# A change to a kernel

A Trainium2 kernel in raw Bass. Each change is traced through the code before it is run; then its result is given, and at the end why.

## The inputs

From the reference program:

~~~python
D_MODEL = 1024
BATCH = 1
SEQ = 256
DEPTH = 2
GRID_W = 64
CTX_LEN = 256
HEAD_DIM = 64
ATTN_WIDTH = D_MODEL // 2
N_Q_HEADS = ATTN_WIDTH // HEAD_DIM
N_KV_HEADS = N_Q_HEADS // 4
GQA_GROUP = N_Q_HEADS // N_KV_HEADS
KV_WIDTH = N_KV_HEADS * HEAD_DIM
POOL_WINDOWS = (2, 4, 8, 16)
N_POOL_GROUPS = len(POOL_WINDOWS)
POOL_WIDTH = D_MODEL // 4
POOL_GROUP = POOL_WIDTH // N_POOL_GROUPS
N_FOURIER_GROUPS = 4
FOURIER_WIDTH = D_MODEL // 4
FOURIER_GROUP = FOURIER_WIDTH // N_FOURIER_GROUPS
MIX_WIDTH = ATTN_WIDTH + POOL_WIDTH + FOURIER_WIDTH
Q_END = ATTN_WIDTH
K_END = Q_END + KV_WIDTH
KV_END = K_END + KV_WIDTH
POOL_END = KV_END + POOL_WIDTH
IN_WIDTH = POOL_END + FOURIER_WIDTH
D_FF = -(-8 * D_MODEL // (3 * 256)) * 256
Q_BLOCK = 128
ROPE_THETA = 10000.0
EPS = 1e-6
CONV_WIDTH = 512
CONV_K = 31
N_HEADS = 8
QK_DIM = 64
V_DIM = 2 * QK_DIM
ATTN_WIDTH_2 = N_HEADS * V_DIM
QK_COLS = N_HEADS * 2 * QK_DIM
D_FF_2 = 4 * D_MODEL
ROPE_BASE = 10000.0
CONV_OFF = 0
def setup_inputs(seed=0):
    out = dict(first_inputs(seed))
    for name, value in second_inputs(seed + 1).items():
        if name != "x":
            out[name + "_2"] = value
    return out
def setup_inputs(seed=0):
    import zlib
    import numpy as np
    out = dict(_drawn_inputs(seed))
    spreads = {}
    factors = {'b_ada': 2.813,
     'g_mix': 5.12,
     'g_ffn': 3.017,
     'q_gain': 8.0,
     'k_gain': 8.0,
     'pool_scale': 7.207,
     'norm1_g_2': 8.0,
     'b_gate_2': 64.0,
     'q_norm_g_2': 28.929,
     'k_norm_g_2': 25.067,
     'lam_q_2': 3.752,
     'lam_k_2': 3.771,
     'attn_norm_g_2': 64.0,
     'b_dw_2': 64.0,
     'conv_ln_g_2': 64.0,
     'conv_ln_b_2': 64.0,
     'norm2_g_2': 6.733}
    for name, (base, spread) in spreads.items():
        noise = np.random.default_rng([zlib.crc32(name.encode()), seed]).standard_normal(out[name].shape)
        drawn = base * np.exp(spread * noise) if base else spread * noise
        out[name] = __import__('jax').numpy.asarray(drawn.astype(out[name].dtype))
    for name, factor in factors.items():
        out[name] = (out[name] * factor).astype(out[name].dtype)
    return out
~~~

## The kernel

This version passes the check below. Parts that the changes do not touch are left out, as marked.

~~~python
from contextlib import ExitStack
import numpy as np
import concourse.bass as bass
from concourse import mybir
P = 128
F32 = mybir.dt.float32
F32R = mybir.dt.float32r
ALU = mybir.AluOpType
ACT = mybir.ActivationFunctionType
AX_X = mybir.AxisListType.X
D = 1024
KD = D // P
NX = 256
NT = 512
HD = 64
FF1 = 2816
FF2 = 4096
CONV_K = 31
PAD = CONV_K // 2
EPS = 1e-6
GRID_W = 64
WINDOWS = (2, 4, 8, 16)
PPAD = 8
RAW = 4
HL = 4
AHEAD = 3
UNIT = 1024
ADA_BANKS = 3
LAYERS = 4
LAM_INIT = [0.8 - 0.6 * float(np.exp(-0.3 * i)) for i in range(2)]
class Step:
    by_k = False
    def __init__(self, kind=None, i=None, number=None, layer=None, src=None, k0=None, nk=None, n=None, role=None, m=None,
                 gain=None, func=None, dst=None, dst_free=None, other=None, free=None, gate=None, wk0=None, tile=None,
                 k=None, ready=None, mat=None, q=None, slot=None, slot_free=None, norm_done=None, block=None, item=None,
                 bank=None, half=None, which=None, stream=None, what=None, idx=None, h=None, j=None, glu=None, ev=None,
                 first=None, qslot=None, kslot=None, vslot=None, c0=None, keys=None, steps=None, units=None,
                 blocks=None, place=None, total=None, psum=None, sq=None, r=None, made=None,
                 ox=None, todo=None):
        self.kind, self.i, self.number, self.layer, self.src, self.k0 = kind, i, number, layer, src, k0
        self.nk, self.n, self.role, self.m, self.gain, self.func = nk, n, role, m, gain, func
        self.dst, self.dst_free, self.other, self.free, self.gate, self.wk0 = dst, dst_free, other, free, gate, wk0
        self.tile, self.k, self.ready, self.mat, self.q, self.slot = tile, k, ready, mat, q, slot
# ... lines 44 to 46 left out
        self.c0, self.keys, self.steps, self.units, self.blocks, self.place = c0, keys, steps, units, blocks, place
        self.todo = todo
        self.total, self.psum, self.sq, self.r, self.made, self.ox = total, psum, sq, r, made, ox
VEC = {}
def _columns():
    at = 0
    for layer in range(LAYERS):
        first = layer < 2
        names = [("b_ada", 48), ("g1", 8), ("g2", 8), ("qg", 1), ("kg", 1)]
        names += [("pscale", 2)] if first else [("b_gate", 16), ("og", 1), ("b_dw", 4), ("ln_g", 4), ("ln_b", 4), ("w_dw", 4 * CONV_K)]
        for name, n in names:
            VEC[layer, name] = (at, at + n)
            at += n
    return at
NVEC = _columns()
def hidden_groups(layer):
    n = (FF1 if layer < 2 else FF2) // P
    return [list(range(a, min(a + 8, n))) for a in range(0, n, 8)]
def plan():
    steps, raw, blocks = [], [], []
# ... lines 67 to 70 left out
    def signal(name, n=1):
        c[name] = c.get(name, 0) + n
        return name, c[name]
    def take(resource, slots, release):
        n = used.get(resource, 0)
        used[resource] = n + 1
        slot = n % slots
        before = last.get((resource, slot))
        last[resource, slot] = release
        return slot, before
    def use_aux(s):
        s.aux_value = signal("aux_read")[1]
        s.aux_free = ("aux_read", s.aux_value - 1)
        s.rd = after("aux_read")
    def step(kind, **kw):
        s = Step(kind=kind, i=counts.get(kind, 0), **kw)
        counts[kind] = s.i + 1
        steps.append(s)
        return s
    def after(name):
        return name, c.get(name, 0)
    def wb(layer, mat, m, src, k0, nk, n, role, **kw):
        w = len(blocks)
        s = step("wb", number=w, layer=layer, src=src, k0=k0, nk=nk, n=n, role=role, m=m, **kw)
        blocks.append((mat, m, kw.get("wk0", 0), nk))
        s.src_ready = after("act_ready" if src == "act" else "mix_ready")
        release = {"q": "out_act", "v": "out_act", "pool": "out_act", "sg": "out_act", "sig": "out_act"}.get(role, "out_dve")
        rel = signal(release)
        s.out, s.out_free = take("out", 2, rel)
        s.rel = rel
        s.mate = None
        return s
    def together(a, b):
        a.mate, b.mate = b, a
    def finish_mix(s, n=1):
        s.mix = signal("mix_ready", n)
    def qk_block(layer, mat, m, n, gain, sq="sq"):
        s = wb(layer, mat, m, "act", 0, KD, n, "q", gain=gain, sq=sq)
        s.sq_free = last.get((sq, 0))
        s.qg, s.qg_free = take("qg", 2, None)
        return s
    def rstd(k, n, ready, mat="ones", sq="sq", q=None):
        s = step("rstd", k=k, n=n, ready=ready, mat=mat, sq=sq, q=q)
        use_aux(s)
        s.y_free = last.get(("y", 0))
        s.ms_free = after("rstd_done")
        if q:
            s.block = q.layer // 2
            s.turned = signal("turn_ready")
            s.pt, s.pt_free = take("pt", 2 if s.block == 0 else 1, signal("turn_read"))
        return s
    def newton(r):
        s = step("newton", r=r, n=r.n)
        r.done = signal("rstd_done")
        last[r.sq, 0] = r.done
        return r
    def qk_norm(q):
        return rstd(HD, q.n, q.rel, "heads", sq=q.sq, q=q)
    def qk_finish(r, dst, slot, dst_free, between=lambda: None):
        q = r.q
        step("turn", q=q, block=q.layer // 2)
        between()
        newton(r)
        s = step("rope", q=q, n=q.n, dst=dst, slot=slot, dst_free=dst_free, norm_done=r.done, block=q.layer // 2)
        s.done = signal("qk_ready")
        last["qg", q.qg] = s.done
        last["y", 0] = s.done
        return s
    def scores(item):
        item.sc = signal("score_exp")
        _, item.sc_free = take("sc", 1, item.sc)
        item.e, item.e_free = take("e", 2, None)
        item.s_done = signal("scores_done")
        last["qT", item.qslot] = item.s_done
        item.number = step("S", item=item).i
    def normalize(item):
        item.p_ready = signal("p_ready")
        step("N", item=item)
    def turn_probs(item):
        s = step("T", item=item)
        s.pt = []
        for h in range(2 if item.first else 1):
            ev = signal("pt_read")
            pt, free = take("pt", 2 if item.first else 1, ev)
            pts, pts_free = take("pts", 2, None)
            s.pt.append(Step(bank=pt, free=free, ev=ev, slot=pts, slot_free=pts_free))
        last["e", item.e] = s.pt[-1].ev
        item.pt = s.pt
    def values(item):
        s = step("PV", item=item)
        item.pv_done = signal("pv_done")
        for p in item.pt:
            last["pts", p.slot] = item.pv_done
        s.pv_free = last.get(("pv", 0))
    def outputs(item):
        s = step("O", item=item)
        if item.first:
            s.hi = signal("lin_hi")
        else:
            s.o_free = last.get(("o", item.oslot))
        last["pv", 0] = signal("mix_ready") if item.first else signal("o_ready")
        item.o_done = last["pv", 0]
# ... lines 173 to 189 left out
    before = None
    def attend_last():
        nonlocal before
        turn_probs(before)
        values(before)
        outputs(before)
        before = None
    def transpose(src, made, v_slot, v_free):
        s = step("tt", src=src, n=made.n, ready=made.rel, slot=v_slot, slot_free=v_free)
        s.ev = signal("pt_read")
        s.pt, s.pt_free = take("pt", 2 if made.layer < 2 else 1, s.ev)
        last[src, 0] = s.ev
        return s
    def ada(layer, bank, half, k, psum="sc"):
        s = step("ada", layer=layer, bank=bank, half=half, k=k, psum=psum)
        s.used = signal("ada_used")
        raw.append(("ada", s))
        if (half, k) == (0, 0):
            s.sc_free = last.get(("sc", 0)) if psum == "sc" else last.get(("pt", 1))
        if (half, k) == (1, KD - 1):
            s.mods = signal("mods_read")
            last[("sc", 0) if psum == "sc" else ("pt", 1)] = s.mods
            signal("mods_ready")
        return s
    def ada_list(layer, banks=range(ADA_BANKS)):
        return [(layer, b, h, k) for b in banks for h in range(2) for k in range(KD)]
    def norm_square(m, n, ready):
        s = step("nacc", m=m, n=n, ready=ready)
        s.sq_done = signal("square_done")
        if m:
            s.acc = signal("square_added")
            s.qg, s.qg_free = take("qg", 2, s.acc)
        else:
            s.sq_free = last.get(("sq", 0))
        return s
    def norm(layer, which, n, fill=(), r=None):
# ... lines 226 to 238 left out
        return s
    def resid(layer, mat, m, k0, nk, n, gate, squares=False, **kw):
        s = wb(layer, mat, m, "mix", k0, nk, n, "resid", gate=gate, **kw)
        s.mods = ("mods_ready", layer * ADA_BANKS + (2 if gate == 16 else 3))
        return s
    def spread(main, fill):
        n = len(main)
        done = 0
        for j, f in enumerate(main):
            f()
            upto = (j + 1) * len(fill) // n
            for g in fill[done:upto]:
                g()
            done = upto
# ... lines 253 to 280 left out
        def down(g, m):
            def go():
                k0 = groups[g][0]
                s = resid(layer, "w_down", m, 0, len(groups[g]), n, 40, wk0=k0)
                s.by_k = True
                if m == KD - 1:
                    state["down_end"] = len(blocks)
                if g == len(groups) - 1 and next_n:
                    norm_square(m, next_n, s.rel)
            return go
# ... lines 291 to 302 left out
    def q_items(first, qslot, kslot, vslot, tile, context, ready):
        out = []
        for stream in range(2 if context else 1):
            for qt in range(2):
                c0 = stream * NX + qt * P
                keys = (NX, NT) if stream else (0, NT)
                out.append(Step(first=first, qslot=qslot, kslot=kslot, vslot=vslot, tile=tile, c0=c0,
                                           keys=keys, ready=ready))
        return out
    def layer_first(layer, ada_head=(), gap=(), r=None):
        both = layer == 0
        n = NT if both else NX
        norm(layer, 1, NT, r=r)
# ... lines 316 to 319 left out
        def block(name, *args):
            def go():
                held[name] = qk_block(layer, *args) if name[0] in "kq" else w(*args[:-1], **args[-1])
            return go
        def turn_norm(name):
            def go():
                held[name, "r"] = qk_norm(held[name])
            return go
        def finish(name, dst, slot):
            def go():
                held[name, "done"] = qk_finish(held[name, "r"], dst, slot, last.get((dst, slot))).done
            return go
        four = [None, None]
        def four_block(i):
            def go():
                four[i] = w("w_fr", i, n, "v", dst="ff", dst_free=last.get(("ff", 0)))
            return go
        def four_transpose(i):
            def go():
                four[i].t = transpose("ff", four[i], ("ft", 0), last.get(("ft", 0)))
            return go
        def four_tokens(i, stream):
            def go():
                s = step("dft", stream=stream, ready=four[i].t.ev, free=last.get(("uc", 0)) if stream == 0 else None)
                use_aux(s)
                last["ft", 0] = s.rd
                four[i].u = s.rd
            return go
        def four_channels(i):
            def go():
                s = step("dfc", n=n, ready=four[i].u, free=last.get(("fd", 0)))
                use_aux(s)
                last["uc", 0] = s.rd
                four[i].f = s.rd
            return go
        made = {}
        def mix_linear(kind, i):
            def go():
                s = step("lin", what=kind, idx=i, n=n, ready=four[i].f if kind == "w_four" else made["windows"].done)
                s.layer = layer
                use_aux(s)
                s.hf, s.hf_free = take("lf", 1, None)
                s.hi = signal("lin_hi")
                s.tile = (4 if kind == "w_pool" else 6) + i
                if kind == "w_pool":
                    last["pd", 0] = s.rd
                else:
                    last["fd", 0] = s.rd
                made[kind, i] = s
            return go
        def mix_low(kind, i):
            def go():
                s = step("linlo", made=made[kind, i])
                finish_mix(s)
                last["lf", 0] = s.mix
            return go
        def pool_block(i):
            def go():
                made["pool", i] = w("w_pl", i, n, "pool", dst_free=last.get(("pu", 0)))
            return go
        def windows():
            pw = step("windows", n=n, ready=made["pool", 1].rel, free=last.get(("pd", 0)))
            pw.done = signal("windows_done")
            last["pu", 0] = pw.done
            made["windows"] = pw
        def v_turn():
            held["vt"] = transpose("vf", held["v"], ("v", 0), last.get(("v", 0))).ev
# ... lines 387 to 414 left out
        norm(layer, 2, n, [lambda a=a: ada(*a) for a in gap])
    def layer_second(layer, ada_head=(), first=(), gap=()):
        both = layer == 2
        n = NT if both else NX
        norm(layer, 1, NT, [lambda a=a: ada(*a, psum="pt") for a in first])
# ... lines 420 to 423 left out
        def conv_taps(count):
            todo = []
            for _ in range(count):
                t = min(range(len(glu)), key=lambda t: (taps_done[t], t))
                if taps_done[t] == CONV_K:
                    break
                before_it = tap_value[t]
                tap_value[t] = signal("tap_done")[1]
                todo.append((t, taps_done[t], before_it))
                taps_done[t] += 1
            if todo:
                step("tap", todo=todo, n=n, layer=layer, glu=[g.rel for g in glu])
        def taps_due(slots, per_head):
            left = 4 * CONV_K - sum(taps_done)
            return left if slots == 1 else max(0, -(-(left - 2 * 3 * slots // per_head) // slots))
# ... lines 439 to 448 left out
        def conv_mean():
            s = step("lnm", n=n, layer=layer)
            s.sum = signal("ln_sum")
            s.taps = after("tap_done")
            use_aux(s)
            state["mean"] = s
        def conv_centre():
            s = step("lnc", n=n, made=state["mean"])
            s.sqs = signal("ln_sq", 4)
            state["centred"] = s
        def conv_squares():
            s = step("lnv", n=n, made=state["centred"])
            state["var"] = signal("ln_sum")
        def conv_rstd():
            state["r"] = rstd(512, n, state["var"], sq="z")
        def conv_scale():
            r = newton(state["r"])
            s = step("lnx", n=n, layer=layer, norm_done=r.done)
            s.x0 = c.get("ln_x", 0)
            signal("ln_x", 4)
            s.h0 = c.get("ln_h", 0)
            signal("ln_h", 4)
            finish_mix(s, 4)
            last["y", 0] = s.mix
        def gate(tile):
            g = w("w_gt", tile, n, "sig", tile=tile)
            g.qg, g.qg_free = take("qg", 2, None)
            return g
        def product(g, mat, m, k0, nk, role):
            y = wb(layer, mat, m, "mix", k0, nk, n, role, other=g)
            if role == "yattn":
                y.done = signal("s_done")
            last["qg", g.qg] = y.rel
            return y
        held = {}
        def head_work(h):
            def k_block():
                held["k", h] = qk_block(layer, "w_k", h, NT, "kg", sq="sqo")
            def v_block():
                held["v", h] = w("w_v", h, NT, "v", dst="vf", dst_free=last.get(("vf", 0)))
            def q_block():
                held["q", h] = qk_block(layer, "w_q", h, n, "qg")
            def k_norm():
                held["k", h] = qk_norm(held["k", h])
            def q_norm():
                held["q", h] = qk_norm(held["q", h])
            def k_done():
                held["kr", h] = qk_finish(held["k", h], "kT", h % 2, last.get(("kT", h % 2)), lambda: conv_taps(3))
            def v_turn():
                held["vt", h] = transpose("vf", held["v", h], ("v", h % 2), last.get(("v", h % 2)))
            def q_done():
                held["qr", h] = qk_finish(held["q", h], "qT", h % 2, last.get(("qT", h % 2)), lambda: conv_taps(3))
            return [q_block, k_block, q_norm, q_done, v_block, k_norm, k_done, v_turn]
        def out_norm(h):
            def square():
                s = step("osq", n=n, slot=h % 2)
                s.ready = held["o", h]
                s.sq_free = last.get(("sq", 0))
                s.done = signal("o_squared")
                held["os", h] = s.done
            def total():
                held["or", h] = rstd(P, n, held["os", h])
            def scale():
                r = newton(held["or", h])
                s = step("ox", n=n, h=h, norm_done=r.done, layer=layer, slot=h % 2)
                s.x = signal("ox_ready")
                s.hi = signal("ox_hi")
                last["y", 0] = s.x
                s.mix_free = None if h < 4 else ("wb_done", state["yconv_end"])
                held["ox", h] = s
            def low():
                s = step("oxlo", ox=held["ox", h])
                finish_mix(s)
                last["o", h % 2] = s.mix
            return [square, total, scale, low]
        def gated_conv(m):
            def go():
                product(gate(m), "w_conv_out", m, 4, 4, "yconv")
                state["yconv_end"] = len(blocks)
            return go
# ... lines 529 to 537 left out
            def mark(h=h):
                held["o", h - 1] = after("o_ready")
# ... lines 540 to 602 left out
        norm(layer, 2, n, [lambda a=a: ada(*a, psum="pt") for a in gap])
# ... lines 604 to 622 left out
    def split_upto(n):
        nonlocal w_at
        while w_at < min(n, len(blocks)):
            stream.append(("w", w_at))
            w_at += 1
# ... lines 628 to 638 left out
    place = {}
# ... lines 640 to 645 left out
    return Step(steps=steps, units=units, blocks=blocks, place=place, total=c)
PLAN = plan()
def build(nc, xin, ctx2, vec, cvec, lamv, wsmall, const, stream, out):
    plan_ = PLAN
    steps, blocks, place = plan_.steps, plan_.blocks, plan_.place
    raw_entries = [e for e in plan_.units if e[0] != "ctx2"]
    with ExitStack() as ctx:
        def sb(name, shape, dt=F32):
            return ctx.enter_context(nc.sbuf_tensor(name, shape, dt))
        def bank(name):
            return ctx.enter_context(nc.psum_tensor(name, [P, 512], F32))
# ... lines 657 to 661 left out
        raw = sb("raw", [P, RAW, UNIT])
        w_hi = sb("w_hi", [P, HL, UNIT], F32R)
        w_lo = sb("w_lo", [P, HL, UNIT], F32R)
# ... lines 665 to 695 left out
        at = [0]
        def part(n):
            at[0] += n
            return consts[:, at[0] - n:at[0]]
# ... lines 700 to 704 left out
        chan_c, chan_s = part(HD), part(HD)
        inv = part(2 * NX).rearrange("p (i t) -> p i t", i=2)
        row = NX + 2 * PAD
        z_pad = stage[:, 0:8 * row].rearrange("p (t s n) -> p t s n", t=4, s=2)
        z_sum = stage[:, 8 * row:8 * row + 4 * NT].rearrange("p (t n) -> p t n", t=4)
        z_sq = stage[:, 0:4 * NT].rearrange("p (t n) -> p t n", t=4)
        merged = stage[:, 0:KD * NT].rearrange("p (m n) -> p m n", m=KD)
        prow = NX + 2 * PPAD
        p_in = stage[:, 0:4 * prow].rearrange("p (i s n) -> p i s n", i=2, s=2)
        p_out = stage[:, 1088:2112].rearrange("p (i n) -> p i n", i=2)
        f_in = stage[:, 2112:2624]
        f_tok = stage[:, 2624:3136].rearrange("p (t n) -> p t n", t=4)
        f_dft = stage[:, 3136:4160].rearrange("p (c n) -> p c n", c=2)
        p_sum = [stage[:, 4160:4704].rearrange("p (s n) -> p s n", s=2),
                 stage[:, 4704:5248].rearrange("p (s n) -> p s n", s=2)]
        f_chan = o_t
        spare = dft.rearrange("p j n -> p (j n)")
        sq_o = spare[:, 0:NT]
        squares_of = {"sq": sq, "sqo": sq_o, "z": z_sq[:, 0, :]}
        o_rows = [o_t[:, :], spare[:, NT:2 * NT]]
        ada_turn = stage[:, 4336:4848]
        def col(layer, name, j=0, n=1):
            a = VEC[layer, name][0] + j
            return vecs[:, a:a + n]
        names = """wb_done out_act out_dve hi_ready lo_ready ada_used mods_read mods_ready square_done square_added
            aux_ready aux_read guess_ready rstd_done xn_ready xh_ready act_ready qk_ready windows_done pt_ready pt_read
            scores_done max_ready score_exp p_ready pv_done mix_ready lin_hi hid_hi relu_done tap_done o_ready
            o_squared ox_ready ox_hi ln_sum ln_sq ln_x ln_h s_done ln_done vec_in cond_in x_in const_in ctx2_in small_in stored
            silu_ready turn_ready turn_read dve_seq act_seq pool_seq bank_zero lam_ready sum_exp""".split()
        S = {n: ctx.enter_context(nc.semaphore(n)) for n in names}
        landed = [ctx.enter_context(nc.semaphore(f"landed{j}")) for j in range(RAW)]
        block = ctx.enter_context(nc.Block())
        def wait(eng, what):
            if what is not None and what[1] > 0:
                eng.wait_ge(S[what[0]], what[1])
        def wait_landed(eng, r):
            eng.wait_ge(landed[r % RAW], 16 * (r // RAW + 1))
        def halves(n):
            return range(n // NX)
        last_block = len(blocks)
        @block.sync
        def _(sp):
            sp.dma_start(cv[:, :, :, :], cvec).then_inc(S["cond_in"], 16)
            sp.dma_start(vecs[:, :], vec).then_inc(S["vec_in"], 16)
            sp.dma_start(lam_in[:, :, :], lamv).then_inc(S["vec_in"], 16)
            r = 0
            offset = 0
            for kind, what in plan_.units:
                if kind == "ctx2":
                    wait(sp, what)
                    sp.dma_start(x[:, :, NX:NT], ctx2).then_inc(S["ctx2_in"], 16)
                    continue
                if r == RAW:
                    sp.dma_start(x[:, :, :], xin).then_inc(S["x_in"], 16)
                    sp.dma_start(consts[:, 0:5 * P], const[:, 0:5 * P]).then_inc(S["const_in"], 16)
                if r == 16:
                    sp.dma_start(consts[:, 5 * P:], const[:, 5 * P:]).then_inc(S["const_in"], 16)
                    sp.dma_start(small[:, :, :], wsmall).then_inc(S["small_in"], 16)
                if r >= RAW:
                    before = raw_entries[r - RAW]
                    if before[0] == "w":
                        sp.wait_ge(S["lo_ready"], before[1] + 1)
                    else:
                        sp.wait_ge(S["ada_used"], before[1].used[1])
                n = UNIT if kind == "ada" else blocks[what][3] * P
                src = stream[offset:offset + P * n].rearrange("(p n) -> p n", p=P)
                sp.dma_start(raw[:, r % RAW, 0:n], src).then_inc(landed[r % RAW], 16)
                offset += P * n
                r += 1
            for s in steps[-KD:]:
                wait(sp, s.rel)
                sp.dma_start(out[s.m * P:(s.m + 1) * P, :], x[:, s.m, 0:NX]).then_inc(S["stored"], 16)
            sp.wait_ge(S["stored"], 16 * KD)
        @block.tensor
        def _(pe):
            seen = {"act": 0, "mix": 0}
            def need(src, name, value):
                if value > seen[src]:
                    seen[src] = value
                    pe.wait_ge(S[name], value)
            for s in steps:
                if s.kind == "lam":
                    pe.wait_ge(S["const_in"], 16)
                    pe.wait_ge(S["lam_ready"], 1)
                    nc.tensor.matmul(pvb[:, 0:4], ones[0:HD, :], lam_prod[:, :], start=True, stop=True).then_inc(S["lam_ready"], 1)
                elif s.kind == "ada":
                    if (s.half, s.k) == (0, 0):
                        wait(pe, s.sc_free)
                        if s.i == 0:
                            pe.wait_ge(S["bank_zero"], 1)
                            pe.wait_ge(S["silu_ready"], 1)
                    wait_landed(pe, s.r)
                    ada_bank = scb[0] if s.psum == "sc" else ptb[1]
                    u = raw[:, s.r % RAW, :].rearrange("p (m q j) -> p q m j", q=4, j=32)
                    for q in range(4):
                        ins = nc.tensor.matmul(ada_bank[32 * q:32 * q + 2, s.half * NX:(s.half + 1) * NX],
                                               cv[:, s.layer // 2, s.k, :], u[:, q], start=(s.k == 0), stop=(s.k == KD - 1))
                    ins.then_inc(S["ada_used"], 1)
                elif s.kind == "wb" and (s.mate is None or s.number < s.mate.number):
                    hi, lo = (act_hi, act_lo) if s.src == "act" else (mix_hi, mix_lo)
                    group = [s] if s.mate is None else [s, s.mate]
                    for g in group:
                        wait(pe, g.out_free)
                    pe.wait_ge(S["lo_ready"], group[-1].number + 1)
                    name, ready = s.src_ready
                    in_order = s.src == "act" or s.by_k
                    for k in range(s.nk):
                        need(s.src, name, ready - s.nk + k + 1 if in_order else ready)
                        xh = hi[:, s.k0 + k, 0:s.n]
                        xl = lo[:, s.k0 + k, 0:s.n]
                        for g in group:
                            assert g.n <= s.n and g.nk == s.nk
                            ps = outb[g.out][:, 0:g.n]
                            wl = w_lo[:, g.number % HL, k * P:(k + 1) * P]
                            wh = w_hi[:, g.number % HL, k * P:(k + 1) * P]
                            nc.tensor.matmul(ps, wl, xh, start=(k == 0), stop=False)
                            nc.tensor.matmul(ps, wh, xl, start=False, stop=False)
                            ins = nc.tensor.matmul(ps, wh, xh, start=False, stop=(k == s.nk - 1))
                            if k == s.nk - 1:
                                ins.then_inc(S["wb_done"], 1)
                elif s.kind == "rstd":
                    wait(pe, s.ready)
                    wait(pe, s.aux_free)
                    m = heads if s.mat == "heads" else ones
                    squares = squares_of[s.sq]
                    nc.tensor.matmul(aux[:, 0:s.n], m, squares[:, 0:s.n], start=True, stop=True).then_inc(S["aux_ready"], 1)
                    if s.q:
                        wait(pe, s.pt_free)
# ... lines 833 to 904 left out
        def _(act):
            chain = [0]
            tables = [None]
            def exp_tables():
                if tables[0] != "exp":
                    nc.scalar.preload_act_table_set("natural_log_exp_and_others")
                    tables[0] = "exp"
            def link(ins):
                chain[0] += 1
                ins.then_inc(S["act_seq"], 1)
                act.wait_ge(S["act_seq"], chain[0])
            def split_hi(number):
                if number >= last_block:
                    return
                wait_landed(act, place[number])
                if number >= HL:
                    act.wait_ge(S["wb_done"], number - HL + 1)
                n = blocks[number][3] * P
                nc.scalar.copy(w_hi[:, number % HL, 0:n], raw[:, place[number] % RAW, 0:n]).then_inc(S["hi_ready"], 1)
            held = []
            def hidden_hi():
                if held:
                    s = held.pop()
                    act.wait_ge(S["out_dve"], s.rel[1])
                    wait(act, s.mix_free)
                    nc.scalar.copy(mix_hi[:, s.j, 0:s.n], e_t[:, 2 + s.hf, 0:s.n]).then_inc(S["hid_hi"], 1)
# ... lines 931 to 933 left out
            for s in steps:
# ... lines 935 to 940 left out
                elif s.kind == "wb":
# ... lines 942 to 944 left out
                    if s.role == "q":
                        wait(act, s.sq_free)
                        wait(act, s.qg_free)
                        act.wait_ge(S["wb_done"], s.number + 1)
                        nc.scalar.activation(squares_of[s.sq][:, 0:s.n], ps, ACT.Square)
                        nc.scalar.activation(qg[:, s.qg, 0:s.n], ps, ACT.Copy, scale=col(s.layer, s.gain)).then_inc(S["out_act"], 1)
                    elif s.role == "v":
                        wait(act, s.dst_free)
                        act.wait_ge(S["wb_done"], s.number + 1)
                        dst = vf if s.dst == "vf" else f_in
                        nc.scalar.copy(dst[:, 0:s.n], ps).then_inc(S["out_act"], 1)
                    elif s.role == "pool":
                        wait(act, s.dst_free)
                        act.wait_ge(S["wb_done"], s.number + 1)
                        nc.scalar.copy(p_in[:, s.m, 0:s.n // NX, PPAD:PPAD + NX],
                                       ps.rearrange("p (s n) -> p s n", n=NX)).then_inc(S["out_act"], 1)
                    elif s.role == "sg":
                        wait(act, s.qg_free)
                        act.wait_ge(S["wb_done"], s.number + 1)
                        tables[0] = None
                        nc.scalar.activation(e_t[:, s.qg, 0:s.n], ps, s.func).then_inc(S["out_act"], 1)
                    elif s.role == "sig":
                        wait(act, s.qg_free)
                        act.wait_ge(S["wb_done"], s.number + 1)
                        tables[0] = None
                        nc.scalar.activation(qg[:, s.qg, 0:s.n], ps, ACT.Sigmoid, bias=col(s.layer, "b_gate", s.tile))\
                            .then_inc(S["out_act"], 1)
                    elif s.role == "hid":
                        held.append(s)
                    elif s.role == "sqr":
                        wait(act, s.sg_free)
                        act.wait_ge(S["wb_done"], s.number + 1)
                        nc.scalar.activation(e_t[:, s.sg, 0:s.n], ps, ACT.Relu).then_inc(S["relu_done"], 1)
                        held.append(s)
                elif s.kind == "nacc":
# ... lines 980 to 985 left out
                    if s.m:
                        wait(act, s.qg_free)
                        nc.scalar.activation(qg[:, s.qg, 0:s.n], x[:, s.m, 0:s.n], ACT.Square).then_inc(S["square_done"], 1)
                    else:
                        wait(act, s.sq_free)
                        nc.scalar.activation(sq[:, 0:s.n], x[:, s.m, 0:s.n], ACT.Square).then_inc(S["square_done"], 1)
                elif s.kind == "rstd":
                    wait(act, s.y_free)
# ... lines 994 to 1060 left out
                    nc.scalar.activation(mix_hi[:, s.h, 0:s.n], o_rows[s.slot][:, 0:s.n], ACT.Copy, scale=col(s.layer, "og")).then_inc(S["ox_hi"], 1)
                elif s.kind == "lnc":
                    act.wait_ge(S["aux_read"], s.made.aux_value)
                    for t in range(4):
                        nc.scalar.activation(z_sq[:, t, 0:s.n], z_sum[:, t, 0:s.n], ACT.Square).then_inc(S["ln_sq"], 1)
                elif s.kind == "lnx":
                    for t in range(4):
                        act.wait_ge(S["ln_x"], s.x0 + t + 1)
                        b = z_sq[:, t, 0:s.n]
                        tables[0] = None
                        link(nc.scalar.activation(b, b, ACT.Silu, scale=col(s.layer, "ln_g", t), bias=col(s.layer, "ln_b", t)))
                        nc.scalar.copy(mix_hi[:, 4 + t, 0:s.n], b).then_inc(S["ln_h"], 1)
                elif s.kind == "merge":
                    wait(act, s.s_done)
                    wait(act, s.act_free)
                    for m in range(KD):
                        nc.scalar.copy(act_hi[:, m, 0:s.n], merged[:, m, 0:s.n]).then_inc(S["xh_ready"], 1)
        @block.gpsimd
        def _(pool):
            chain = [0]
            def link(ins):
                chain[0] += 1
                ins.then_inc(S["pool_seq"], 1)
                pool.wait_ge(S["pool_seq"], chain[0])
            for s in steps:
                if s.kind != "windows":
                    continue
                ns = s.n // NX
                pool.wait_ge(S["const_in"], 32)
                wait(pool, s.ready)
                for i in range(2):
                    u = p_in[:, i, 0:ns, :]
                    a, b = p_sum[0][:, 0:ns, :], p_sum[1][:, 0:ns, :]
                    link(nc.gpsimd.tensor_tensor(a[:, :, 1:prow], u[:, :, 0:prow - 1], u[:, :, 1:prow], ALU.add))
                    link(nc.gpsimd.tensor_tensor(b[:, :, 2:prow - 1], a[:, :, 1:prow - 2], a[:, :, 3:prow], ALU.add))
                    top, bottom = a, b
                    if i == 1:
                        link(nc.gpsimd.tensor_tensor(a[:, :, 4:prow - 3], b[:, :, 2:prow - 5], b[:, :, 6:prow - 1], ALU.add))
                        link(nc.gpsimd.tensor_tensor(b[:, :, 8:prow - 7], a[:, :, 4:prow - 11], a[:, :, 12:prow - 3], ALU.add))
                    for g, t in enumerate((top, bottom)):
                        rows = slice(HD * g, HD * g + HD)
                        for h in range(ns):
                            dst = p_out[rows, i, h * NX:(h + 1) * NX]
                            link(nc.gpsimd.tensor_tensor(dst, t[rows, h, PPAD:PPAD + NX], inv[rows, i, :], ALU.mult))
                            ins = nc.gpsimd.tensor_tensor(dst, dst, u[rows, h, PPAD:PPAD + NX], ALU.subtract)
                            if (i, g, h) == (1, 1, ns - 1):
                                ins.then_inc(S["windows_done"], 1)
                            else:
                                link(ins)
        @block.vector
        def _(dve):
            chain = [0]
            held = []
            def link(ins):
                chain[0] += 1
                ins.then_inc(S["dve_seq"], 1)
                dve.wait_ge(S["dve_seq"], chain[0])
            def split_lo(number):
                if number >= last_block:
                    return
                dve.wait_ge(S["hi_ready"], number + 1)
                n = blocks[number][3] * P
                nc.vector.tensor_tensor(w_lo[:, number % HL, 0:n], raw[:, place[number] % RAW, 0:n],
                                        w_hi[:, number % HL, 0:n].bitcast(F32), ALU.subtract).then_inc(S["lo_ready"], 1)
            due = []
            def split_due(s=None):
                if due:
                    split_lo(due.pop())
                if s is None:
                    return
                if s.layer in (1, 3) and s.role in ("q", "v", "pool", "glu", "sig", "yconv", "yattn"):
                    due.append(s.number + AHEAD)
                else:
                    split_lo(s.number + AHEAD)
            def hidden_lo():
                if held:
                    s = held.pop()
                    dve.wait_ge(S["hid_hi"], s.hi[1])
                    nc.vector.tensor_tensor(mix_lo[:, s.j, 0:s.n], e_t[:, 2 + s.hf, 0:s.n],
                                            mix_hi[:, s.j, 0:s.n].bitcast(F32), ALU.subtract).then_inc(S["mix_ready"], 1)
            nc.vector.memset(scb[0][:, :], 0.0).then_inc(S["bank_zero"], 1)
            nc.vector.memset(eps[:, :], EPS).then_inc(S["bank_zero"], 1)
            nc.vector.memset(stage[:, 0:4 * prow], 0.0)
            dve.wait_ge(S["vec_in"], 32)
            nc.vector.tensor_tensor(lam_prod[:, :], lam_in[:, 0, :], lam_in[:, 1, :], ALU.mult).then_inc(S["lam_ready"], 1)
            for j in range(2):
                og = col(2 + j, "og")
                nc.vector.tensor_scalar(og, og, 1.0 - LAM_INIT[j], None, ALU.mult)
            for s in steps:
                if s.kind == "lam":
                    dve.wait_ge(S["lam_ready"], 3)
# ... lines 1152 to 1158 left out
                if s.kind == "ada" and (s.half, s.k) == (1, KD - 1):
                    dve.wait_ge(S["ada_used"], s.used[1])
                    tr = p_t[:, :, :, :].rearrange("p a b c -> p (a b c)")[:, 0:512] if s.psum == "sc" else ada_turn
                    nc.vector.transpose(tr, (scb[0] if s.psum == "sc" else ptb[1])[:, :]).then_inc(S["mods_read"], 1)
                    dve.wait_ge(S["mods_read"], s.mods[1])
                    b0 = 16 * s.bank
                    md = mods[:, s.layer, b0:b0 + 16, :]
                    bias = col(s.layer, "b_ada", b0, 16).rearrange("p (m o) -> p m o", o=1).to_broadcast([P, 16, 2])
                    link(nc.vector.tensor_tensor(md, tr.rearrange("p (m j) -> p m j", j=32)[:, :, 0:2], bias, ALU.add))
                    if s.bank == 1:
                        nc.vector.tensor_copy(md[:, 0:1, 0:1], md[:, 0:1, 0:1]).then_inc(S["mods_ready"], 1)
                    else:
                        m0 = 8 if s.bank == 0 else 32
                        g = col(s.layer, "g1" if s.bank == 0 else "g2", 0, 8).rearrange("p (m o) -> p m o", o=1).to_broadcast([P, 8, 2])
                        sc = mods[:, s.layer, m0:m0 + 8, :]
                        nc.vector.scalar_tensor_tensor(out=sc, in0=sc, scalar=1.0, in1=g, op0=ALU.add, op1=ALU.mult)\
                            .then_inc(S["mods_ready"], 1)
                elif s.kind == "wb":
                    ps = outb[s.out][:, 0:s.n]
# ... lines 1178 to 1180 left out
                    if s.role == "hid":
                        dve.wait_ge(S["out_act"], s.other.rel[1])
                        wait(dve, s.hf_free)
                        dve.wait_ge(S["wb_done"], s.number + 1)
                        nc.vector.tensor_tensor(e_t[:, 2 + s.hf, 0:s.n], e_t[:, s.other.qg, 0:s.n], ps, ALU.mult).then_inc(S["out_dve"], 1)
                        hidden_lo()
                        split_due(s)
                        held.append(s)
                    elif s.role == "sqr":
                        dve.wait_ge(S["relu_done"], s.relu[1])
                        wait(dve, s.hf_free)
                        nc.vector.tensor_tensor(e_t[:, 2 + s.hf, 0:s.n], e_t[:, s.sg, 0:s.n], ps, ALU.mult).then_inc(S["out_dve"], 1)
                        hidden_lo()
                        split_due(s)
                        held.append(s)
                    elif s.role == "glu":
                        if s.m == 0:
                            for c0 in (0, PAD + NX):
                                link(nc.vector.memset(z_pad[:, :, :, c0:c0 + PAD], 0.0))
                        dve.wait_ge(S["out_act"], s.other.rel[1])
                        dve.wait_ge(S["wb_done"], s.number + 1)
                        nc.vector.tensor_tensor(z_pad[:, s.m, 0:s.n // NX, PAD:PAD + NX],
                                                e_t[:, s.other.qg, 0:s.n].rearrange("p (s n) -> p s n", n=NX),
                                                ps.rearrange("p (s n) -> p s n", n=NX), ALU.mult).then_inc(S["out_dve"], 1)
                    elif s.role == "resid":
                        wait(dve, s.mods)
                        dve.wait_ge(S["wb_done"], s.number + 1)
                        for h in halves(s.n):
                            cols = slice(h * NX, (h + 1) * NX)
                            ins = nc.vector.scalar_tensor_tensor(
                                out=x[:, s.m, cols], in0=ps[:, cols], scalar=mods[:, s.layer, s.gate + s.m, h:h + 1],
                                in1=x[:, s.m, cols], op0=ALU.mult, op1=ALU.add)
                        ins.then_inc(S["out_dve"], 1)
                    elif s.role == "yconv":
                        dve.wait_ge(S["out_act"], s.other.rel[1])
                        dve.wait_ge(S["wb_done"], s.number + 1)
                        nc.vector.tensor_tensor(merged[:, s.m, 0:s.n], qg[:, s.other.qg, 0:s.n], ps, ALU.mult).then_inc(S["out_dve"], 1)
                    elif s.role == "yattn":
                        dve.wait_ge(S["out_act"], s.other.rel[1])
                        dve.wait_ge(S["wb_done"], s.number + 1)
                        if s.m > 1:
                            dve.wait_ge(S["s_done"], s.done[1] - 2)
                        t = e_t[:, 2 + s.m % 2, 0:s.n]
                        nc.vector.tensor_tensor(t, qg[:, s.other.qg, 0:s.n], ps, ALU.mult).then_inc(S["out_dve"], 1)
                        dve.wait_ge(S["out_dve"], s.rel[1])
                        nc.vector.tensor_tensor(merged[:, s.m, 0:s.n], merged[:, s.m, 0:s.n], t, ALU.add).then_inc(S["s_done"], 1)
                elif s.kind == "nacc" and s.m:
                    dve.wait_ge(S["square_done"], s.sq_done[1])
                    if s.acc[1] > 1:
                        dve.wait_ge(S["square_added"], s.acc[1] - 1)
                    nc.vector.tensor_tensor(sq[:, 0:s.n], sq[:, 0:s.n], qg[:, s.qg, 0:s.n], ALU.add).then_inc(S["square_added"], 1)
                elif s.kind == "rstd":
                    if s.q:
# ... lines 1234 to 1240 left out
                elif s.kind == "nx":
                    dve.wait_ge(S["rstd_done"], s.norm_done[1])
                    def xn(m):
                        nc.vector.tensor_tensor(e_t[:, m % 2, 0:s.n], x[:, m, 0:s.n], rs[:, 0:s.n], ALU.mult).then_inc(S["xn_ready"], 1)
                    def lo(m):
                        dve.wait_ge(S["xh_ready"], s.h0 + m + 1)
                        if m % 2:
                            link(nc.vector.tensor_copy(act_hi[:, m, 0:s.n], e_t[:, m % 2, 0:s.n]))
                        nc.vector.tensor_tensor(act_lo[:, m, 0:s.n], e_t[:, m % 2, 0:s.n], act_hi[:, m, 0:s.n].bitcast(F32),
                                                ALU.subtract).then_inc(S["act_ready"], 1)
                    xn(0)
                    for m in range(1, KD):
# ... lines 1253 to 1282 left out
                elif s.kind == "linlo":
                    made = s.made
                    dve.wait_ge(S["lin_hi"], made.hi[1])
                    nc.vector.tensor_tensor(mix_lo[:, made.tile, 0:made.n], vf[:, 0:made.n], mix_hi[:, made.tile, 0:made.n].bitcast(F32),
                                            ALU.subtract).then_inc(S["mix_ready"], 1)
                elif s.kind == "S":
                    it = s.item
# ... lines 1290 to 1309 left out
                elif s.kind == "O":
# ... lines 1311 to 1313 left out
                    if it.first:
                        dve.wait_ge(S["lin_hi"], s.hi[1])
                        nc.vector.tensor_tensor(mix_lo[:, it.tile, cols], pvb[:, 0:P], mix_hi[:, it.tile, cols].bitcast(F32),
                                                ALU.subtract).then_inc(S["mix_ready"], 1)
                    else:
                        wait(dve, s.o_free)
# ... lines 1320 to 1331 left out
                elif s.kind == "tap":
                    for t, j, before in s.todo:
# ... lines 1334 to 1340 left out
                        else:
                            dve.wait_ge(S["tap_done"], before)
                            nc.vector.scalar_tensor_tensor(out=dst, in0=src, scalar=w, in1=dst, op0=ALU.mult, op1=ALU.add)\
                                .then_inc(S["tap_done"], 1)
# ... lines 1345 to 1366 left out
                elif s.kind == "lnx":
                    dve.wait_ge(S["rstd_done"], s.norm_done[1])
                    def zn(t):
                        nc.vector.tensor_tensor(z_sq[:, t, 0:s.n], z_sum[:, t, 0:s.n], rs[:, 0:s.n], ALU.mult).then_inc(S["ln_x"], 1)
                    def zlo(t):
                        dve.wait_ge(S["ln_h"], s.h0 + t + 1)
                        nc.vector.tensor_tensor(mix_lo[:, 4 + t, 0:s.n], z_sq[:, t, 0:s.n],
                                                mix_hi[:, 4 + t, 0:s.n].bitcast(F32), ALU.subtract).then_inc(S["mix_ready"], 1)
                    zn(0)
                    for t in range(1, 4):
# ... lines 1377 to 1379 left out
                elif s.kind == "merge":
                    for m in range(KD):
                        dve.wait_ge(S["xh_ready"], s.h0 + m + 1)
                        nc.vector.tensor_tensor(act_lo[:, m, 0:s.n], merged[:, m, 0:s.n], act_hi[:, m, 0:s.n].bitcast(F32),
                                                ALU.subtract).then_inc(S["act_ready"], 1)
def weight_block(inputs, layer_of, mat, m, k0, nk):
    first = layer_of < 2
    i = layer_of % 2
# ... lines 1388 to 1393 left out
        elif mat in ("w_k", "w_v", "w_pl", "w_fr"):
# ... lines 1395 to 1407 left out
        at = {"w_ca": 0, "w_cg": 512, "w_q": 1024, "w_k": 2048, "w_v": 3072, "w_gt": 4096}
        if mat in at:
# ... lines 1410 to 1419 left out
    for kind, what in PLAN.units:
# ... lines 1421 to 1429 left out
def constants():
# ... lines 1431 to 1448 left out
    both = np.concatenate([np.cos(turn), np.sin(turn)], axis=1)
# ... lines 1450 to 1453 left out
    parts += [np.tile(np.cos(turn) * scale, (2, 1)), np.tile(-np.sin(turn) * scale, (2, 1))]
# ... lines 1455 to 1458 left out
    parts.append(np.repeat(counts, HD, axis=0).reshape(2, P, NX).transpose(1, 0, 2).reshape(P, -1))
    return np.ascontiguousarray(np.concatenate([a.astype(f) for a in parts], axis=1))
def pack_vectors(inputs):
    out = np.zeros((P, NVEC), np.float32)
    def put(layer, name, a):
        c0, c1 = VEC[layer, name]
        out[:, c0:c1] = a
    for layer in range(LAYERS):
        i = layer % 2
        tiles = lambda a: a.reshape(-1, P).T
        if layer < 2:
# ... lines 1470 to 1472 left out
            put(layer, "qg", np.tile(inputs["q_gain"][i], 2)[:, None])
            put(layer, "kg", np.tile(inputs["k_gain"][i], 2)[:, None])
            put(layer, "pscale", tiles(inputs["pool_scale"][i]))
        else:
# ... lines 1477 to 1479 left out
            put(layer, "qg", np.tile(inputs["q_norm_g_2"][i], 2)[:, None])
            put(layer, "kg", np.tile(inputs["k_norm_g_2"][i], 2)[:, None])
# ... lines 1482 to 1504 left out
def kernel(**inputs):
    import concourse.bacc as bacc
    from concourse.bass_utils import run_bass_kernel_spmd
    inputs = {k: np.asarray(v) for k, v in inputs.items()}
    arrays = layouts(inputs)
    nc = bacc.Bacc("TRN2", target_bir_lowering=False, num_devices=1)
    aps = [nc.dram_tensor(n, a.shape, mybir.dt.from_np(a.dtype), kind="ExternalInput").ap() for n, a in arrays.items()]
    out = nc.dram_tensor("out", (D, NX), F32, kind="ExternalOutput").ap()
    build(nc, *aps, out)
    r = run_bass_kernel_spmd(nc, [arrays], core_ids=[0])
    return np.ascontiguousarray(r.results[0]["out"].T)[None]
~~~

## The check

Each version is built for the chip and then run in the instruction-level simulator with its race detector on. The run must end, and the outputs must be finite and agree with the reference within bounds. A version can fail by a data race, a semaphore race, a deadlock, NaN or inf, wrong values, a read of memory that it has not written, or a refusal by the build. The simulator fills memory that was never written with NaN and refuses most reads of bytes that still belong to an earlier tile. The race detector takes semaphore waits and drains, with what follows from them, as order. Queue order serves between TensorE's matmuls and transposes, except in the row-tile case below; on another engine it does not order a compute instruction's write after an earlier compute instruction's read, whatever the distance. It also counts as data races, when nothing orders them, two engines on one PSUM bank and 32-partition quadrant, reads included; two matmuls from different row tiles of one tiling mode into one bank and quadrant; and two Pool instructions in which different Q7 cores both read or both write the same 16 partitions, the cores being counted from each operand's start partition. A wait on an engine's compute instruction covers its earlier compute instructions. Most reads of SBUF or PSUM bytes last written under another tensor's name are refused, padding included.

## Change 1, to the kernel above

~~~diff
--- before.py
+++ after.py
@@ -726,7 +726,7 @@
         def col(layer, name, j=0, n=1):
             a = VEC[layer, name][0] + j
             return vecs[:, a:a + n]
-        names = """wb_done out_act out_dve hi_ready lo_ready ada_used mods_read mods_ready square_done square_added
+        names = """wb_done out_act out_dve hi_ready lo_dve lo_pool ada_used mods_read mods_ready square_done square_added
             aux_ready aux_read guess_ready rstd_done xn_ready xh_ready act_ready qk_ready windows_done pt_ready pt_read
             scores_done max_ready score_exp p_ready pv_done mix_ready lin_hi hid_hi relu_done tap_done o_ready
             o_squared ox_ready ox_hi ln_sum ln_sq ln_x ln_h s_done ln_done vec_in cond_in x_in const_in ctx2_in small_in stored
@@ -742,6 +742,19 @@
         def halves(n):
             return range(n // NX)
         last_block = len(blocks)
+        lo_by, lo_at = [], []
+        lo_count = {"lo_dve": 0, "lo_pool": 0}
+        for s in steps:
+            if s.kind == "wb":
+                mat = blocks[s.number][0]
+                near_windows = s.layer < 2 and mat in ("w_k", "w_v", "w_pl", "w_fr", "w_q")
+                on_dve = near_windows or s.number < AHEAD or (s.layer % 2 == 1 and s.number % 2 == 0)
+                name = "lo_dve" if on_dve else "lo_pool"
+                lo_count[name] += 1
+                lo_by.append(name)
+                lo_at.append(lo_count[name])
+        def wait_lo(eng, number):
+            eng.wait_ge(S[lo_by[number]], lo_at[number])
         @block.sync
         def _(sp):
             sp.dma_start(cv[:, :, :, :], cvec).then_inc(S["cond_in"], 16)
@@ -763,7 +776,7 @@
                 if r >= RAW:
                     before = raw_entries[r - RAW]
                     if before[0] == "w":
-                        sp.wait_ge(S["lo_ready"], before[1] + 1)
+                        wait_lo(sp, before[1])
                     else:
                         sp.wait_ge(S["ada_used"], before[1].used[1])
                 n = UNIT if kind == "ada" else blocks[what][3] * P
@@ -805,7 +818,8 @@
                     group = [s] if s.mate is None else [s, s.mate]
                     for g in group:
                         wait(pe, g.out_free)
-                    pe.wait_ge(S["lo_ready"], group[-1].number + 1)
+                    for g in group:
+                        wait_lo(pe, g.number)
                     name, ready = s.src_ready
                     in_order = s.src == "act" or s.by_k
                     for k in range(s.nk):
@@ -1082,7 +1096,16 @@
                 chain[0] += 1
                 ins.then_inc(S["pool_seq"], 1)
                 pool.wait_ge(S["pool_seq"], chain[0])
+            def split_lo(number):
+                if number >= last_block or lo_by[number] != "lo_pool":
+                    return
+                pool.wait_ge(S["hi_ready"], number + 1)
+                n = blocks[number][3] * P
+                nc.gpsimd.tensor_tensor(w_lo[:, number % HL, 0:n], raw[:, place[number] % RAW, 0:n],
+                                        w_hi[:, number % HL, 0:n].bitcast(F32), ALU.subtract).then_inc(S["lo_pool"], 1)
             for s in steps:
+                if s.kind == "wb":
+                    split_lo(s.number + AHEAD)
                 if s.kind != "windows":
                     continue
                 ns = s.n // NX
@@ -1107,6 +1130,7 @@
                                 ins.then_inc(S["windows_done"], 1)
                             else:
                                 link(ins)
+                pool.wait_ge(S["windows_done"], s.done[1])
         @block.vector
         def _(dve):
             chain = [0]
@@ -1116,12 +1140,12 @@
                 ins.then_inc(S["dve_seq"], 1)
                 dve.wait_ge(S["dve_seq"], chain[0])
             def split_lo(number):
-                if number >= last_block:
+                if number >= last_block or lo_by[number] != "lo_dve":
                     return
                 dve.wait_ge(S["hi_ready"], number + 1)
                 n = blocks[number][3] * P
                 nc.vector.tensor_tensor(w_lo[:, number % HL, 0:n], raw[:, place[number] % RAW, 0:n],
-                                        w_hi[:, number % HL, 0:n].bitcast(F32), ALU.subtract).then_inc(S["lo_ready"], 1)
+                                        w_hi[:, number % HL, 0:n].bitcast(F32), ALU.subtract).then_inc(S["lo_dve"], 1)
             due = []
             def split_due(s=None):
                 if due:
~~~

### Trace

1. The hunks, in order.
- `names`: semaphore `lo_ready` is replaced by `lo_dve` and `lo_pool`, one semaphore more.
- New tables `lo_by`, `lo_at` and helper `wait_lo`: each weight block goes to VectorE or Pool, with a running count per semaphore.
- Sync queue: the refill of `raw[:, r % RAW]` waits through `wait_lo(sp, before[1])`.
- TensorE: one `wait_lo` per block of the group, before reading `w_lo`, `w_hi`.
- Pool: new `split_lo`, a `tensor_tensor` reading `raw` and `w_hi`, writing `w_lo`, incrementing `lo_pool`; issued at each `wb` step for `s.number + AHEAD`.
- Pool: `pool.wait_ge(S["windows_done"], s.done[1])` after each windows step.
- VectorE: `split_lo` skips Pool's blocks and increments `lo_dve`.

2. Indexing of the tables. `wb` sets `number=w` with `w = len(blocks)` and appends the step at once, so `wb` steps appear in number order and `lo_by[number]` belongs to block `number`. Blocks 0, 1, 2 satisfy `s.number < AHEAD` and go to VectorE with `lo_at` 1, 2, 3. Pool's first call is for block 0 + 3, so it never has to cover 0 to 2. Every later number n is reached once, at step n-3, and numbers from `last_block` on return early. Both engines issue in rising number, so a count of `lo_at[n]` identifies block n, provided completions on one engine are covered by the wait. The check's rule, "A wait on an engine's compute instruction covers its earlier compute instructions", gives that. No other printed line uses `lo_ready`; the lines left out cannot be examined for it.

3. Writes to `w_lo` by Pool against TensorE's earlier reads. Block n uses slot n % 4, last read by block n-4. Pool waits `hi_ready >= n + 1`. That increment sits on the copy in `split_hi`, which follows `act.wait_ge(S["wb_done"], number - HL + 1)`. For n = 7: `wb_done >= 4`, so block 3, slot 3, is finished. The same `split_hi` has `wait_landed`, so `raw` is loaded, and the copy itself wrote `w_hi`. All three operands are ordered through `hi_ready`. The slot's previous `w_lo` writer, block n-4's split, was waited on by TensorE before that `wb_done`.

4. Refill of `raw`. Entry r overwrites the slot of entry r-4, and `wait_lo(sp, before[1])` names exactly that block's split on whichever engine did it. ScalarE's read of the slot precedes through `hi_ready`. Slot reuse stays safe.

5. TensorE group. With mates on different engines a single wait would not do; the loop `for g in group: wait_lo(pe, g.number)` waits on both. For a pair (n, n+1), Pool needs `hi_ready >= n + 2`, the same value VectorE needed, so no new cycle arises there.

6. Deadlock through the windows step. Pool blocks there on `const_in >= 32` and on `s.ready`, the release of `w_pl` block 1, numbered p. Could TensorE need a Pool split that sits behind this wait? Blocks up to p with a Pool owner were issued at steps up to p-3, before the windows step. Could a split ahead of the windows step wait on something that needs `windows_done`? With q the last `wb` before windows, Pool waits at most for `hi_ready >= q + 4`. The call site of `split_hi` is left out; its printed condition is `wb_done >= q`, that is blocks 0 to q-1, all placed before the windows step in plan order. `const_in` reaches 32 with the DMA issued at `r == 16` on the sync queue, whose refills up to there wait for the uses of entries below 12; the order in `layer_first` is left out. The printed lines form no cycle.

7. Legality of the new Pool instruction. All operands are SBUF, so the ban on PSUM for GpSimd is not touched. Inputs are `raw` (F32) and `w_hi...bitcast(F32)`; the output `w_lo` is declared F32R. Whether GpSimd may write float32r, the Trainium skill does not say. This is an open build risk with no printed line for or against. Shapes are [128, n] with n up to 8 · 128 = 1024 = `UNIT`.

8. Neighbours on Pool: split after split. Consecutive Pool blocks occur, for instance every block of layer 2, since `s.layer % 2 == 1` is false and `near_windows` needs `s.layer < 2`. No `link` stands between them. The Trainium skill, "GPSIMD Engine Reference", warns that consecutive Pool instructions are no barrier between Q7 cores. Here every operand starts at partition 0 with 128 partitions, so core k handles partitions 16k to 16k+15 in both, and the slots n % 4 and (n+1) % 4 differ. No two different cores meet on one 16-partition group.

9. Neighbours on Pool: windows, then split. The last windows instruction has `g = 1`, `rows = slice(64, 128)`. Counting from the start partition, core 0 reads and writes partitions 64 to 79, where a split uses core 4. That fits the detector's Pool rule if unordered. The last instruction increments `windows_done`, and the new line `pool.wait_ge(S["windows_done"], s.done[1])` waits on it: value 1 for layer 0, 2 for layer 1, from `pw.done = signal("windows_done")`. This order is closed.

10. Neighbours on Pool: split, then windows. Pool never waits on `lo_pool`. The first windows instruction is the add on `a`, all 128 partitions from 0, so it maps cores as a split does. It is wrapped in `link`: increment `pool_seq`, then wait on it. That wait covers the earlier Pool instructions, including any split still in flight. The first `rows = 64:128` instruction comes several links later, after `g = 0`. So each offset instruction is ordered after all earlier splits, even if `near_windows` missed a block.

11. Windows to windows. Layer 0's last instruction and layer 1's first are now also separated by the wait of step 9.

12. Waits lost on VectorE. For Pool's blocks VectorE no longer runs `dve.wait_ge(S["hi_ready"], number + 1)`. That wait implied `wb_done >= number - 3` and everything ScalarE had issued before that copy. Did a VectorE write lean on it? The printed roles carry their own waits: `hid` has `out_act`, `hf_free`, `wb_done`; `resid` has `s.mods`, `wb_done`; `yconv` and `yattn` have `out_act`, `wb_done`; `sqr` has `relu_done`, which follows ScalarE's `wb_done` wait. The `glu` memsets of `z_pad` at `s.m == 0` come before that role's waits and alias `stage`, last used as `p_in`, `p_out`, `f_in` or `merged` one layer earlier. Between lie the previous layer's `resid` steps, each with `dve.wait_ge(S["wb_done"], s.number + 1)`, after matmuls that consumed the mix or act tiles derived from those reads. `hidden_lo` writes `mix_lo` after `hid_hi`, which follows `wait(act, s.mix_free)`. `lo_dve` increments also no longer pass VectorE's progress to TensorE for Pool's blocks; TensorE's printed waits on `out_free` and `src_ready` cover its PSUM writes and tile reads directly. Lines 1178 to 1180 and several step kinds are left out.

13. Shared port and values. The VectorE/GpSimd port lock only delays. The subtraction is the same fp32 difference, so `w_lo` is unchanged in value.

14. Weighing. No fault follows from the printed lines. The riskiest new access is a full-width Pool split beside the `rows = 64:128` windows instructions, closed after by `pool.wait_ge(S["windows_done"], s.done[1])` and before by the first `link`. Next come a possible refusal of the float32r output on GpSimd, and an order lost with the `hi_ready` wait in unprinted VectorE code. The forecast is a pass.

Verdict before the run: it passes the check (chance of passing: 66 in 100).

### Result

The version passed the check. It also gave the right result on a Trainium2 chip.

## Why change 1 passed

A near version failed with a data race:

~~~text
RaceCondition: Serialization hazard (Pool instruction with Q7 core 0 reading SBUF partitions 64-79 then Pool instruction with Q7 core 4 reading SBUF partitions 64-79): the earlier instruction is Pool instruction #27 and engine Pool is only synchronized with Pool instructions through #26 when the current instruction issues; two Q7 cores both reading, or both writing, the same 16 SBUF partitions at the same time can corrupt data and hang the Pool engine (seen on trn2 hardware). Make the Pool engine wait for the earlier instruction's completion before it issues the current one.
Earlier instruction:
[cut]
~~~

From that version to this one:

~~~diff
--- before.py
+++ after.py
@@ -1131,4 +1131,5 @@
                             else:
                                 link(ins)
+                pool.wait_ge(S["windows_done"], s.done[1])
         @block.vector
         def _(dve):
~~~

The change puts part of the weight-split subtractions on Pool, which before ran only the windows steps. The weakest place is the first split after a windows step.

The last windows instruction, at `(i, g, h) == (1, 1, ns - 1)`, uses `rows = slice(64, 128)` and is the only one without `link`. The message states the rule: two Q7 cores both reading, or both writing, the same 16 partitions at once can corrupt data and hang Pool. Cores count from the operand's start partition, so that instruction reads partitions 64-79 with core 0, while a split over all 128 partitions reads them with core 4. Different buffers do not help.

The near version lacks `pool.wait_ge(S["windows_done"], s.done[1])`, and its message names core 0 then core 4 on 64-79, with Pool synchronized through #26 and #27 earlier. Layer 0 has `ns = 2`: 6 adds plus 2·2·2·2 = 16 gives 22 instructions, 21 linked, so only the last is uncovered. The message is cut before it prints the two instructions. By the code, that subtract is the only Pool instruction that starts at partition 64 with no wait behind it, and a split is the new full-width instruction that can follow it.

In the original kernel Pool's next instruction was layer 1's windows, behind `wait(pool, s.ready)`, which likely follows `windows_done` through `last["pu", 0] = pw.done`. A split waits only on `hi_ready`. The opposite order is closed by the first `link`.

The trace in hindsight. Step 9 decided it, naming the core 0 / core 4 pair and the `windows_done` wait; step 10 closed the reverse order.

Step 10's "several links later" holds: the first `rows = 64:128` instruction follows 2 + 2·ns links, 6 in layer 0 and 4 in layer 1. 

Steps 2, 6 and 12 rested on left-out lines (other uses of `lo_ready`, the call site of `split_hi`, the order in `layer_first`, VectorE's unprinted kinds). Step 7 left the float32r output open. The pass settles these: the build accepted Pool writing `w_lo`, nothing deadlocked, and the detector found no order lost with VectorE's `hi_ready` wait. The separate chip run gave right values.

To carry over. When new work is moved onto Pool, compare each new instruction's start partition with that of its Pool neighbours. Where different Q7 cores would both read or both write the same 16 partitions, even in different buffers, check that semaphore waits or drains, with what follows from them, order the earlier instruction before Pool issues the later one: for instance a Pool wait on the semaphore of the earlier instruction or of a Pool compute instruction after it, or on a signal that another engine gives after such a wait.
